# A change to a kernel

A Trainium2 kernel in raw Bass. Each change is traced through the code before it is run; then its result is given, and at the end why.

## The inputs

From the reference program:

~~~python
D_MODEL = 1024
BATCH = 1
SEQ = 128
DEPTH = 1
DEC_BATCH = 1
DEC_SEQ = 256
PAST_LEN = 128
GRID_W = 64
D_CONV = D_MODEL
D_RNN = D_MODEL
N_RNN_HEADS = 8
RNN_HEAD_DIM = D_RNN // N_RNN_HEADS
CONV_MIX_W = 3
CONV_MIX_LEFT = 1
RNN_CONV_W = 4
RNN_CONV_LEFT = 2
RG_C = 8.0
N_GROUPS = 4
EXPERTS_PER_GROUP = 8
N_EXPERTS = N_GROUPS * EXPERTS_PER_GROUP
TOP_K = 2
D_EXPERT = 512
EPS = 1e-6
D_IN = 3 * D_CONV + 2 * D_RNN + 2 * D_MODEL
IN_SPLITS = (D_CONV, 2 * D_CONV, 3 * D_CONV, 3 * D_CONV + D_RNN, 3 * D_CONV + 2 * D_RNN,
             3 * D_CONV + 2 * D_RNN + D_MODEL)
F32 = jnp.float32
kernel_name = 'hybrid_conv_rglru_hmoe_diffusion_step'
~~~

The reference program's inputs, by name, type and shape:

~~~text
x_prompt: float32 [1, 128, 1024]
x_sample: float32 [1, 256, 1024]
state_rnn: float32 [1, 1, 2, 1024]
c: float32 [1, 1024]
c_ctx: float32 [1024]
w_ada: float32 [1, 1024, 6144]
b_ada: float32 [1, 6144]
g_norm1: float32 [1, 1024]
g_norm2: float32 [1, 1024]
w_in: float32 [1, 1024, 7168]
conv_w: float32 [1, 3, 1024]
w_conv_out: float32 [1, 1024, 1024]
rnn_conv_w: float32 [1, 4, 1024]
rnn_conv_b: float32 [1, 1024]
w_gate_a: float32 [1, 2, 8, 128, 128]
b_gate_a: float32 [1, 2, 1024]
w_gate_x: float32 [1, 2, 8, 128, 128]
b_gate_x: float32 [1, 2, 1024]
lam: float32 [1, 2, 1024]
w_rnn_out: float32 [1, 1024, 1024]
w_o: float32 [1, 1024, 1024]
w_router_group: float32 [1, 1024, 4]
b_router_group: float32 [1, 4]
w_router_expert: float32 [1, 1024, 32]
b_router_expert: float32 [1, 32]
w1: float32 [1, 32, 1024, 512]
w3: float32 [1, 32, 1024, 512]
w2: float32 [1, 32, 512, 1024]
g_final: float32 [1024]
~~~

## The kernel

This version passes the check below. Parts that the changes do not touch are left out, as marked.

~~~python
from contextlib import ExitStack
import concourse.bass as bass
from concourse import mybir
F32 = mybir.dt.float32
F32R = mybir.dt.float32r
U32 = mybir.dt.uint32
I32 = mybir.dt.int32
ALU = mybir.AluOpType
ACT = mybir.ActivationFunctionType
AX_X = mybir.AxisListType.X
P = 128
EPS = 1e-6
RG_C = 8.0
GRID_W = 64
def layer_program(nc, x_prompt, x_sample, state_rnn, c, c_ctx, w_ada, b_ada, g_norm1, g_norm2, w_in,
# ... lines 16 to 18 left out
    D = w_o.shape[1]
# ... lines 20 to 22 left out
    TT = T // P
    KD = D // P
# ... lines 25 to 28 left out
    JF = FE // P
    assert NP_TOK == P and D == 1024 and FE == 512 and NS_TOK % GRID_W == 0
    CW = 512
    CT = CW // P
# ... lines 33 to 36 left out
    QUART = KD * CW // 4
    BANKS = 8
# ... lines 39 to 43 left out
    CAP = 64
    OB = 4
    OC = (T - CAP) // OB
    OT = OB * OC
    assert CAP + OT == T
# ... lines 49 to 51 left out
    CVW, RCW, RCB, BGA, BGX, LAM, NPAR = 96, 120, 152, 160, 176, 192, 208
    NPA = 96
    h2_dram = nc.dram_tensor("h2_rows", [T, D], F32).ap()
    oy_dram = nc.dram_tensor("overflow_rows", [NE * OT, D], F32).ap()
# ... lines 56 to 65 left out
    U_COL = {"b": 0, "c": D, "v": 2 * D, "xr": 3 * D, "g": 4 * D, "ma": 5 * D, "mb": 6 * D}
# ... lines 67 to 76 left out
    WO_ON = [("wo", 0, 0), ("wo", 0, 1), ("x1T", 0, 0), ("x1T", 0, 1), ("wo", 1, 0), ("route", 0), ("wo", 1, 1),
             ("rank", 0), ("x1T", 1, 0), ("x1T", 1, 1), ("wo", 2, 0), ("route", 1), ("x1T", 2, 0), ("wo", 2, 1),
             ("rank", 1), ("x1T", 2, 1), ("route", 2), ("rank", 2), ("count",), ("x0",), ("list",)]
# ... lines 80 to 96 left out
                if j > 4:
                    stream.append(("adaC", j - 1))
                chunks.append(("ada", j))
                stream.append(("adaR", j))
    stream += [("adaC", 11)]
    add_chunk("yb", 0)
    stream += [("modT",), ("rc",)]
    add_chunk("yb", 1)
    add_chunk("ya", 0)
    add_chunk("ya", 1)
    stream += [("state",)]
    NSPLIT = len(chunks)
    chunks += [("wo", 0), ("wo", 1)]
    stream += WO_ON
    N_OF = {s: n for n, s in enumerate(stream)}
    C_OF = {s: n for n, s in enumerate(chunks)}
    SPLIT = [n for n in range(NSPLIT) if chunks[n][0] != "ada"]
    NQ = 4 * len(SPLIT)
    N1 = len(chunks)
    PAIRS = NE // 2
    assert len(N_OF) == len(stream) and N1 % SLOTS == 0 and NQ % SUBS == 0
    with ExitStack() as ctx:
        def sb(name, shape, dt=F32):
            return ctx.enter_context(nc.sbuf_tensor(name, shape, dt))
        def sem(name):
            return ctx.enter_context(nc.semaphore(name))
        CHUNK = 4 * KD * CW
        HALF = P // 2
        assert CAP == HALF
        TROWS = 80
        XW, ZW = KD * HALF, JF * HALF
# ... lines 128 to 131 left out
        sizes = {name: -(-size // 32) * 32 for name, size in sizes.items()}
        arena = sb("arena", [P, sum(sizes.values()) // 4])
        base, at = {}, nc.sbuf_base - sum(sizes.values())
        for name, size in sizes.items():
# ... lines 136 to 139 left out
        ring = over("ring", "ring", [P, SLOTS, KD * CW])
        gate_w = over("gate_w", "gw", [P, KD * CW])
        cp = over("cp", "cp", [P, 2 * 4 * CG])
        h_hl = over("h_hl", "ra", [P, 2, KD, T], F32R)
        mod_sb = over("mod_sb", "gw", [P, 3, 2, D])
        x_T = over("x_T", "ra", [P, KD, HALF])
        zT_buf = over("zT_buf", "ra", [P, ZW], offset=4 * XW)
        slot5 = over("slot5", "ra", [P, KD * CW], offset=MHL)
# ... lines 148 to 154 left out
        slot6 = over("slot6", "lru", [P, KD * CW], offset=4 * KD * T)
        slot7 = over("slot7", "lru", [P, KD * CW], offset=4 * KD * T + CHUNK)
        row_junk = over("row_junk", "lru", [P, D], offset=4 * KD * T + 2 * CHUNK)
        assert 4 * KD * T + 2 * CHUNK + 4 * D <= sizes["lru"] + sizes["sub"]
        oh = sb("oh", [P, 2 * TT * 2 * NE + TT * NE + TT * 2 * 2 * CAP])
        pT = sb("pT", [P, NPAR])
        ident = sb("ident", [P, P])
        ones = sb("ones", [P, P])
        before = sb("before", [P, P])
# ... lines 164 to 166 left out
        assert TT * CAP <= 32 * KD
# ... lines 168 to 181 left out
        rank = sb("rank", [P, TT, 2])
        wts = sb("wts", [P, TT, 2])
        slot_f = sb("slot_f", [P, TT, 2])
        lists = sb("lists", [CAP, NE], U32)
        slot_token = sb("slot_token", [P, NE])
        slot_weight = sb("slot_weight", [CAP, NE])
        token_col = sb("token_col", [P, 4])
        weight_col = sb("weight_col", [CAP, 4])
        idx = [sb(f"idx{s}", [CAP, 1], U32) for s in range(2)]
# ... lines 191 to 193 left out
        bank = [ctx.enter_context(nc.psum_tensor(f"bank{i}", [P, 512], F32)) for i in range(BANKS)]
        x_in_rows = xcy[:, 0:TT * D].rearrange("p (t d) -> p t d", t=TT)
# ... lines 196 to 200 left out
        rank_oh = oh[:, 2 * n_oh + TT * NE:2 * n_oh + TT * NE + TT * 2 * 2 * CAP]\
            .rearrange("p (t k c r) -> p t k c r", t=TT, k=2, c=2)
        sel = cvec[:, :, :].rearrange("p k n -> p (k n)")[:, 0:TT * CAP].rearrange("p (t c) -> p t c", t=TT)
        x1_gained = cp[:, 2 * D:3 * D]
# ... lines 205 to 216 left out
        xs = lru[:, 0:TT * D].rearrange("p (t d) -> p t d", t=TT)
        junk = lru[:, TT * D:TT * D + D]
# ... lines 219 to 222 left out
        G2 = cp[:, 0:2 * D].rearrange("p (c d) -> p c d", c=2)
        gfin = cp[:, 2 * D:3 * D]
        gtmp = xrp[:, :, 0:T]
        xrp_f = xrp[:, :, :].rearrange("p b t -> p (b t)")
        wo_tmp = xrp_f[:, 0:CW]
        par_rows = xrp_f[:, 0:2 * P].rearrange("p (j n) -> p j n", j=2)
        ABUF = 4
        arow = xcy[:, 0:ABUF * CW].rearrange("p (s n) -> p s n", s=ABUF)
        arow_late = oh[:, 0:CW]
        mod_rows = xrp_f[0:2 * 4 * KD, CW:CW + P]
        st_sb = xrp_f[0:16, CW + P:CW + 2 * P]
        le = xrp_f[:, CW:CW + TT * NE].rearrange("p (t e) -> p t e", t=TT)
        rank_m = xrp_f[:, 0:2 * NE].rearrange("p (k e) -> p k e", k=2)
        h2 = xcy[:, 0:2 * D].rearrange("p (b d) -> p b d", b=2)
        x1T = xcy[:, 2 * D:3 * D].rearrange("p (k t) -> p k t", k=KD)
        xg = xcy[:, 0:2 * D].rearrange("p (b d) -> p b d", b=2)
        y_hl = over("y_hl", "lru", [P, 2, CW], F32R)
        y_gated = lru[:, D:D + 3 * CW].rearrange("p (b n) -> p b n", b=3)
        last_gated = xcy[:, 0:4 * CW].rearrange("p (b n) -> p b n", b=4)
        token_oh = [over(f"token_oh{s}", "xrp", [P, T], F32R, offset=4 * T * s) for s in range(2)]
        assert 2 * T <= 2 * (TG + 3) and D + 3 * CW + FE <= KD * T
        sil = lru[0:CAP, D + 3 * CW:D + 3 * CW + FE]
        z_rows = xcy[:, 2 * D:2 * D + FE]
        z = z_rows[0:CAP, :].rearrange("t (j p) -> t p j", j=JF)
# ... lines 247 to 251 left out
        oy = slot5[:, 2048:2048 + D]
        olist_f = slot5[0:OC, 2048 + D:2048 + D + OB * NE].bitcast(U32)
        olist = olist_f.rearrange("p (b e) -> p b e", b=OB)
        yg = ring[:, 0:TT, :].rearrange("p b (k d) -> p b k d", k=KD * CW // D)
        o_rows = ring[:, 3, 0:TT * D].rearrange("p (b d) -> p b d", b=TT)
        o_junk = ring[:, 3, TT * D:(TT + 1) * D]
# ... lines 258 to 262 left out
        tile_done = sem("tile_done")
        bank_free = [sem(f"bank_free{s}") for s in range(BANKS)]
# ... lines 265 to 291 left out
        c_ready = sem("c_ready")
        conv_done = sem("conv_done")
        hg_ready = sem("hg_ready")
        merged_ready = sem("merged_ready")
        selectors = sem("selectors")
        gain_ready = sem("norm2_gain_ready")
        mod_out = sem("modulation_out")
        mod_in = [sem(f"modulation_in{v}") for v in range(4)]
        gfin_in = sem("g_final_in")
        state_out = sem("state_out")
        x1_ready = sem("x1_ready")
        h2_ready = sem("h2_ready")
# ... lines 304 to 309 stand in the diff
        both_ready = sem("both_ready")
        wr_ready = sem("router_times_gain")
        places_ready = sem("places_ready")
        step_p = sem("gpsimd_step")
        onehots_ready = sem("onehots_ready")
        weights_ready = sem("weighted_picks_ready")
        weights_done = sem("slot_weights_summed")
        slot_weights = sem("slot_weights_ready")
        token_cols = sem("token_columns")
        weight_cols = sem("weight_columns")
        bias_in = sem("router_bias_in")
        flag_ready = sem("flag_ready")
        idx_ready = sem("idx_ready")
        gathers_begun = sem("gathers_begun")
        xg_in = [sem(f"xg_in{s}") for s in range(2)]
        xg_used = sem("xg_transposed")
        xT_a = sem("x_blocks_by_scalar")
        xT_v = sem("x_blocks_by_vector")
# ... lines 328 to 368 left out
        def wait_tile(eng, name):
            eng.wait_ge(tile_done, N_OF[name] + 1)
        def wait_read(eng, name):
            n = N_OF[name]
            eng.wait_ge(bank_free[n % BANKS], n // BANKS + 1)
# ... lines 374 to 390 left out
        def write_lo(eng, q, done):
            src, pair = quarter(q)
            eng.wait_ge(hi_ready, q + 1)
            eng.tensor_tensor(pair[:, 1], src, pair[:, 0].bitcast(F32), ALU.subtract).then_inc(done, 1)
# ... lines 395 to 401 left out
                    wait_split(eng, SUBS - 1)
                wait_split(eng, 4 * SPLIT.index(n) + 3)
            else:
                wait_tile(eng, ("wo", TT - 1, chunks[n][1]))
        def chunk_src(kind, half):
            if kind == "ada":
                return ada_v[:, :, CW * half:CW * (half + 1)]
            if kind in U_COL:
                a = U_COL[kind] + CW * half
                return win_v[:, :, a:a + CW]
            src = {"ya": wco_v, "yb": wro_v, "wo": wo_v}[kind]
            return src[:, :, CW * half:CW * (half + 1)]
# ... lines 414 to 419 stand in the diff
        IN_RING = (0, 1, 5, 6)
        assert NE % LAP == 0 and 3 * LAP % MSLOTS == 0
        def moe_slot(s, w):
            return (3 * s + w) % MSLOTS
        def wait_weights(eng, i, s, w):
            n = moe_slot(s, w)
            before_moe = N1 // SLOTS if n in IN_RING else 0
            eng.wait_ge(moe_landed[n], 16 * (i * (3 * LAP // MSLOTS) + (3 * s + w) // MSLOTS + 1 + before_moe))
        @block.sync
        def _(eng):
            def rows_of(dst, src, sem_):
                eng.dma_start(dst, src).then_inc(sem_, 16)
# ... lines 432 to 443 left out
            for n, (kind, half) in enumerate(chunks):
# ... lines 445 to 449 left out
                if n == 6:
                    for x, src in enumerate((w_gate_a, w_gate_x)):
# ... lines 452 to 504 left out
            with eng.If(most > CAP):
# ... lines 506 to 519 left out
        def _(eng):
            eng.memset(ident[:, :], 0.0).then_inc(consts, 1)
            eng.memset(ones[:, :], 1.0).then_inc(consts, 1)
            eng.wait_ge(consts, 2)
            eng.affine_select(out=ident[:, :], in_=ident[:, :], compare_op=ALU.not_equal, fill=1.0,
# ... lines 525 to 531 left out
            def gather(e, s):
# ... lines 533 to 535 left out
                eng.indirect_dma_start(out=xg[0:CAP, s, :], out_offset=None, in_=h2_dram[:, :],
                                       in_offset=bass.IndirectOffsetOnAxis(ap=idx[s][:, 0:1], axis=0),
                                       bounds_check=T - 1, oob_is_err=False).then_inc(xg_in[s], 16)
# ... lines 539 to 549 left out
            def times_gain(t, half):
                cols = slice(half * CW, (half + 1) * CW)
# ... lines 552 to 556 left out
            def token_rows(t):
# ... lines 558 to 560 left out
                eng.tensor_scalar(r[:, 50:52], r[:, 46:48], float(NE // 2), float(CAP - 1), ALU.is_ge, ALU.mult)
                then(eng.tensor_scalar(r[:, 52:54], r[:, 52:54], -1.0, None, ALU.add))
                for k in range(2):
                    eng.tensor_scalar(rank_oh[:, t, k, :, :], iota[:, 0:CAP].unsqueeze(1).to_broadcast([P, 2, CAP]),
# ... lines 565 to 574 left out
            wait_read(eng, ("yb", KD - 1))
            eng.wait_ge(mod_in[2], 16)
            times_gain(0, 0)
            times_gain(0, 1)
            times_gain(1, 0)
            token_rows(0)
            times_gain(1, 1)
            times_gain(2, 0)
            token_rows(1)
            times_gain(2, 1)
            token_rows(2)
            wait_read(eng, ("list",))
            eng.wait_ge(flag_ready, 1)
# ... lines 588 to 607 stand in the diff
                    weight_column(i * 4 + s, s)
            eng.wait_ge(added, 6 * (NE - 1))
            for b in range(2, 4):
                eng.wait_ge(gated, 6 * (NE - 1) + b + 1)
                rows = x_rows[:, b // 2, (b % 2) * CW:(b % 2 + 1) * CW]
                eng.tensor_tensor(rows, rows, last_gated[:, b - 2, :], ALU.add).then_inc(added_last, 1)
            eng.wait_ge(flag_ready, 1)
            most = eng.value_load(flag[0:1, 0:1], min_val=0, max_val=T)
            with eng.If(most > CAP):
                eng.wait_ge(o_list, 1)
                with eng.Fori(0, NE) as e:
                    eng.wait_ge(o_end, e + 1)
                    for b in range(OB):
# ... lines 621 to 639 left out
        def _(eng):
            def open_tile(name):
                n = N_OF[name]
                if n >= BANKS:
                    eng.wait_ge(bank_free[n % BANKS], n // BANKS)
                return bank[n % BANKS]
            def transpose_params(j):
                rows = (NPA, NPAR - NPA)[j]
                ps = open_tile(("par", j))
                eng.wait_ge(params_in[j], 16 * (7 if j == 0 else 6))
                eng.transpose(ps[:, 0:rows], par_rows[0:rows, j, :], ident[0:rows, 0:rows])\
                    .then_inc(tile_done, 1)
            def transpose_x(k):
                ps = open_tile(("xT", k))
                eng.wait_ge(xs_ready, TT)
                for t in range(TT):
                    mm = eng.transpose(ps[:, t * P:(t + 1) * P], xs[:, t, k * P:(k + 1) * P], ident[:, :])
                mm.then_inc(tile_done, 1)
            def ada_rows(j):
# ... lines 659 to 665 left out
                mm.then_inc(tile_done, 1)
            def ada_columns(j):
                ps = open_tile(("adaC", j))
                rows = arow[:, j, :] if j < 4 else arow_late
                eng.wait_ge(selectors, 1)
                wait_read(eng, ("adaR", j))
                for m in range(CT):
                    mm = eng.matmul(ps[:, 2 * m:2 * m + 2], rows[:, m * P:(m + 1) * P], selc[:, :],
                                    start=True, stop=True)
                mm.then_inc(tile_done, 1)
            def transpose_mod():
# ... lines 677 to 680 left out
                eng.transpose(ps[0:2 * 4 * KD, 0:P], mod2[:, :, :, :].rearrange("p c v k -> p (c v k)"), ident[:, :])\
                    .then_inc(tile_done, 1)
            def router_constants():
# ... lines 684 to 691 left out
                mm.then_inc(tile_done, 1)
            def first_project(kind, x):
# ... lines 694 to 702 left out
                for m in range(SUBS):
# ... lines 704 to 707 left out
                    mm.then_inc(tile_done, 1)
                project(kind, 0, x, range(SUBS, CT))
            def project(kind, half, x, ms=range(CT), ready=None):
                for m in ms:
                    ps = open_tile((kind, CT * half + m))
                    q = quarter_of(kind, CT * half + m)
                    _, pair = quarter(q)
                    wait_split(eng, q)
                    for k in range(KD):
                        if ready is not None and m == 0:
# ... lines 718 to 722 left out
                    mm.then_inc(tile_done, 1)
            def gates(b):
                for h in (2 * b, 2 * b + 1):
                    eng.wait_ge(xc_ready, h + 1)
                    for d in range(2):
                        for x in range(2):
                            ps = open_tile(("gate", h, d, x))
                            eng.matmul(ps[:, 0:TG], gw[:, x, d, h, :], xc[:, h, :],
                                       start=True, stop=True).then_inc(tile_done, 1)
# ... lines 732 to 735 left out
            for n, item in enumerate(W_IN):
# ... lines 737 to 759 left out
            eng.transpose(ps[0:16, 0:P], stc[:, :], ident[:, :]).then_inc(tile_done, 1)
            def out_rows(t, half, between=()):
# ... lines 762 to 772 left out
                mm.then_inc(tile_done, 1)
            def transpose_x1(t, half):
                ps = open_tile(("x1T", t, half))
                eng.wait_ge(x1_ready, 2 * t + half + 1)
                for m in range(4):
                    k = 4 * half + m
                    mm = eng.transpose(ps[:, m * P:(m + 1) * P], x_rows[:, t, k * P:(k + 1) * P], ident[:, :])
                mm.then_inc(tile_done, 1)
            def route(t):
                ps = open_tile(("route", t))
                eng.wait_ge(wr_ready, 2)
                for k in range(KD):
                    if k % 4 == 0:
                        wait_read(eng, ("x1T", t, k // 4))
# ... lines 787 to 804 stand in the diff
                for u in range(t):
                    eng.matmul(ps[:, 0:NE], ones[:, :], both[:, u, :], start=(u == 0), stop=False)
                eng.matmul(ps[:, 0:NE], before[:, :], both[:, t, :], start=(t == 0), stop=True)\
                    .then_inc(tile_done, 1)
            def count_tokens():
                ps = open_tile(("count",))
                for t in range(TT):
                    mm = eng.matmul(ps[:, 0:NE], ones[:, :], both[:, t, :], start=(t == 0),
                                    stop=(t == TT - 1))
                mm.then_inc(tile_done, 1)
            def list_tokens(ts):
                ps = bank[N_OF[("list",)] % BANKS]
                if ts[0] == 0:
                    open_tile(("list",))
                eng.wait_ge(onehots_ready, ts[-1] + 1)
                eng.wait_ge(places_ready, ts[-1] + 1)
                for t in ts:
                    for k in range(2):
                        mm = eng.matmul(ps[:, 0:NE], rank_oh[:, t, k, :, :].rearrange("p c r -> p (c r)"), tok_oh[:, t, k, :],
                                        start=(t == 0 and k == 0), stop=(t == TT - 1 and k == 1))
                if ts[-1] == TT - 1:
                    mm.then_inc(tile_done, 1)
            def out_with_transposes(t, half, *blocks):
                out_rows(t, half, [("x1T", *b) for b in blocks])
            tile_work = {"x1T": transpose_x1}
            out_rows(0, 0)
            out_rows(0, 1)
            out_with_transposes(1, 0, (0, 0), (0, 1))
            route(0)
            out_rows(1, 1)
            rank_tokens(0)
            out_with_transposes(2, 0, (1, 0), (1, 1))
# ... lines 837 to 862 stand in the diff
                for t in range(TT):
                    for k in range(2):
                        mm = eng.matmul(bank[7][0:CAP, 0:NE], rank_oh[:, t, k, 0, :], pick[:, t, k, :],
                                        start=(t == 0 and k == 0), stop=(t == TT - 1 and k == 1))
                mm.then_inc(weights_done, 1)
            def spread(i, s, e, bs):
                eng.wait_ge(y_lo_done, e + 1)
                eng.wait_ge(onehot_ready, e + 1)
                for b in bs:
                    t, half = b // 2, b % 2
                    if not (isinstance(i, int) and i == 0 and s == 0 and b < 3):
                        eng.wait_ge(gated, e * 6 + (b - 2))
                    elif b == 2:
                        eng.wait_ge(slot_weights, 1)
                    eng.matmul(bank[SPREAD[b % 3]][:, :], token_oh[s % 2][:, t * P:(t + 1) * P], y_hl[:, half, :],
# ... lines 878 to 885 stand in the diff
                w1_k, w3_k = (moe_slots[moe_slot(s, w)].rearrange("p (k n) -> p k n", k=KD) for w in range(2))
                ps = bank[2]
# ... lines 888 to 895 stand in the diff
            def z_times(i, s, e, first):
                eng.wait_ge(zT_in, e + 1)
                if not first:
                    eng.wait_ge(y_lo_done, e)
                wait_weights(eng, i, s, 2)
                w = moe_slots[moe_slot(s, 2)].rearrange("p (j n) -> p j n", j=JF)
                ps = bank[4]
                for j in range(JF):
                    eng.matmul(ps[0:HALF, :], zT_buf[:, j * HALF:(j + 1) * HALF], w[:, j, 0:CW],
                               start=(j == 0), stop=(j == JF - 1))
                    mm = eng.matmul(ps[HALF:P, :], zT_buf[:, j * HALF:(j + 1) * HALF], w[:, j, CW:D],
                                    start=(j == 0), stop=(j == JF - 1))
                mm.then_inc(y_done, 1)
            def transpose_z(e):
                eng.wait_ge(z_ready, e + 1)
                rows = z_rows.rearrange("t (j p) -> t j p", j=JF)
                for j in range(JF):
                    mm = eng.transpose(bank[6][:, j * P:j * P + TROWS], rows[0:TROWS, j, :], ident[0:TROWS, 0:TROWS])
                mm.then_inc(zT_done, 1)
            def expert(i, s, last=False):
                e = i * LAP + s
                first = isinstance(i, int) and i == 0 and s == 0
# ... lines 918 to 924 stand in the diff
                if not last and not first:
                    transpose_rows(e + 1, 1 - s % 2, 16 * (i * (LAP // 2) + (s + 1) // 2 + (1 - s % 2)))
                spread_before(range(3, 6))
                transpose_z(e)
                z_times(i, s, e, first)
# ... lines 930 to 935 stand in the diff
                for s in range(LAP):
                    expert(i, s)
            for s in range(LAP):
                expert(NE // LAP - 1, s, last=(s == LAP - 1))
            spread(NE // LAP - 1, LAP - 1, NE - 1, range(6))
            eng.wait_ge(flag_ready, 1)
            most = eng.value_load(flag[0:1, 0:1], min_val=0, max_val=T)
            with eng.If(most > CAP):
                eng.wait_ge(added, 6 * NE - 2)
                eng.wait_ge(added_last, 2)
                for b in range(OB):
                    for t in range(TT):
                        for k in range(2):
                            eng.wait_ge(o_onehot, (b * TT + t) * 2 + k + 1)
                            mm = eng.matmul(bank[0][0:OC, b * NE:(b + 1) * NE],
# ... lines 951 to 954 left out
                with eng.Fori(0, NE) as e:
                    eng.wait_ge(o_xg_in, e * (16 * OB) + 16 * OB)
                    for b in range(OB):
                        rows = oxg[0:OC, b, :].rearrange("t (p k) -> t k p", k=KD)
                        eng.wait_ge(o_xgT, e * (2 * OB) + 2 * b + 1)
                        for k in range(KD):
                            mm = eng.transpose(bank[k // 4][:, (k % 4) * OC:(k % 4 + 1) * OC],
                                               rows[:, k, :], ident[0:OC, 0:OC])
# ... lines 963 to 966 left out
                    for j in range(JF):
                        eng.wait_ge(o_z, e * JF + j + 1)
                        for m in range(2):
                            w = ring[:, m, :].rearrange("p (k n) -> p k n", k=KD)
                            for k in range(KD):
                                mm = eng.matmul(bank[2 + m][:, 0:OT], w[:, k, j * P:(j + 1) * P],
# ... lines 973 to 977 left out
                    for b in range(OB):
                        eng.wait_ge(o_y, e * (2 * OB) + 2 * b + 1)
                        for half in range(2):
                            for j in range(JF):
                                mm = eng.matmul(bank[4 + half][0:OC, :], oz[:, j, b * OC:(b + 1) * OC],
# ... lines 983 to 986 left out
        def _(eng):
# ... lines 988 to 992 left out
            def tile(name):
                n = N_OF[name]
                eng.wait_ge(tile_done, n + 1)
                return bank[n % BANKS], bank_free[n % BANKS]
            fed = [0]
            def feed(last_q):
                while fed[0] <= min(last_q, NQ - 1):
# ... lines 1000 to 1004 left out
                    eng.activation(pair[:, 0], src, ACT.Copy).then_inc(hi_ready, 1)
                    fed[0] += 1
            def ada_copy(j):
# ... lines 1008 to 1015 left out
                eng.activation(dst, ps[:, :], ACT.Copy).then_inc(free, 1)
# ... lines 1017 to 1042 left out
            for name, number in START[2:]:
                if name == "xT":
                    ps, free = tile(("xT", number))
                    eng.activation(xTr[:, number, :], ps[:, 0:T], ACT.Copy).then_inc(free, 1)
# ... lines 1047 to 1049 left out
            for k in range(KD):
                eng.wait_ge(h_whole, k + 1)
                eng.activation(h_hl[:, 0, k, :], xTr[:, k, :], ACT.Copy).then_inc(act_hi, 1)
# ... lines 1053 to 1055 left out
            def copy_xr(h):
# ... lines 1057 to 1059 left out
                eng.activation(xrp[:, h % 2, 2:2 + NP_TOK], ps[:, 0:NP_TOK], ACT.Copy)
                eng.activation(xrp[:, h % 2, 2 + S0:2 + TG], ps[:, NP_TOK:T], ACT.Copy)\
                    .then_inc(free, 1)
                feed_behind("xr", h)
            def gate_sigmoids(b):
                if b >= 1:
                    eng.wait_ge(batch_done, b)
                for h in (2 * b, 2 * b + 1):
                    for d in range(2):
                        for x, (dst, bias) in enumerate(((r_b, BGA), (i_b, BGX))):
# ... lines 1070 to 1073 left out
            def gate_exps(b):
                for h in (2 * b, 2 * b + 1):
                    for d in range(2):
                        for x in range(2):
                            n = N_OF[("gate", h, d, x)]
                            eng.wait_ge(bank_free[n % BANKS], n // BANKS + 1)
# ... lines 1080 to 1094 left out
            def copy_c(half):
                for m in range(CT):
# ... lines 1097 to 1099 left out
                    eng.activation(cpad[:, m, 1:1 + NP_TOK], ps[:, 0:NP_TOK], ACT.Copy)
                    eng.activation(cpad[:, m, 2 + NP_TOK:].rearrange("p (r q) -> p r q", r=ROWS)[:, :, 0:GRID_W],
                                   ps[:, NP_TOK:T].rearrange("p (r q) -> p r q", r=ROWS), ACT.Copy)\
# ... lines 1103 to 1158 left out
            for kind, dst in (("ma", SA), ("mb", SB)):
                for k in range(KD):
# ... lines 1161 to 1165 left out
                    if kind == "mb":
                        eng.wait_ge(hg_ready, KD)
                        eng.activation(hs_hl[:, 0, k, :], hs[:, k, :], ACT.Copy).then_inc(act_hi, 1)
# ... lines 1169 to 1171 left out
            for k in range(KD):
                feed_behind("yb", k)
                if k == CT - 1:
                    ps, free = tile(("modT",))
                    eng.activation(mod_rows, ps[0:2 * 4 * KD, 0:P], ACT.Copy).then_inc(free, 1)
                    wait_read(eng, ("modT",))
                    eng.dma_start(mod_dram[:, :], mod_rows).then_inc(mod_out, 16)
                if k == 2:
                    for kk in range(KD):
                        wait_read(eng, ("b", kk))
                        eng.activation(h_hl[:, 0, kk, :], ya_in[:, kk, :], ACT.Copy).then_inc(act_hi, 1)
# ... lines 1183 to 1186 left out
            eng.activation(st_sb, ps[0:16, 0:P], ACT.Copy).then_inc(free, 1)
# ... lines 1188 to 1190 left out
            def x1_copy(t, half):
                ps, free = tile(("x1T", t, half))
                if half == 0 and t >= 1:
                    wait_tile(eng, ("route", t - 1))
                eng.activation(x1T[:, 4 * half:4 * half + 4, :].rearrange("p k t -> p (k t)"),
                               ps[:, :], ACT.Copy).then_inc(free, 1)
# ... lines 1197 to 1204 left out
            def store(t):
                eng.wait_ge(h2_ready, t + 1)
                eng.dma_start(h2_dram[t * P:(t + 1) * P, :], h2[:, t % 2, :]).then_inc(h2_out[t], 16)
# ... lines 1208 to 1212 left out
            square(0)
            root(0)
            x1_copy(0, 0)
            x1_copy(0, 1)
            square(1)
            root(1)
            store(0)
            x1_copy(1, 0)
            x1_copy(1, 1)
            store(1)
            x1_copy(2, 0)
            square(2)
# ... lines 1225 to 1238 stand in the diff
                eng.wait_ge(zT_done, e + 1)
                eng.activation(zT_buf[:, :].rearrange("p (j t) -> p j t", j=JF),
                               bank[6][:, :].rearrange("p (j t) -> p j t", j=JF)[:, :, 0:HALF], ACT.Copy)\
                    .then_inc(zT_in, 1)
            def y_hi(i, s, e):
                eng.wait_ge(y_done, e + 1)
                if not (isinstance(i, int) and i == 0 and s == 0):
                    eng.wait_ge(spread_done, e * 6)
                for half in range(2):
                    rows = slice(half * HALF, (half + 1) * HALF)
                    eng.activation(y_hl[rows, half, :], bank[4][rows, :], ACT.Copy).then_inc(y_hi_done, 1)
            def expert(i, s, last=False):
# ... lines 1251 to 1254 left out
                eng.activation(sil, bank[2][HALF:P, :], ACT.Silu).then_inc(silu_done, 1)
                first = isinstance(i, int) and i == 0 and s == 0
                if not last and not first:
# ... lines 1258 to 1260 left out
                if first:
# ... lines 1262 to 1271 left out
            with eng.If(most > CAP):
                with eng.Fori(0, NE) as e:
                    for b in range(OB):
                        eng.wait_ge(o_trans, e * OB + b + 1)
                        eng.activation(oxgT[:, 0:4, b * OC:(b + 1) * OC],
                                       bank[0][:, 0:4 * OC].rearrange("p (k t) -> p k t", k=4),
                                       ACT.Copy).then_inc(o_xgT, 1)
                    for j in range(JF):
                        eng.wait_ge(o_prod, e * (2 * JF) + 2 * j + 1)
                        eng.wait_ge(o_z, e * JF + j + 1)
                        eng.activation(osil, bank[2][:, 0:OT], ACT.Silu).then_inc(o_silu, 1)
                    for b in range(OB):
                        eng.wait_ge(o_down, e * OB + b + 1)
                        eng.activation(oy[0:OC, 0:512], bank[4][0:OC, :], ACT.Copy).then_inc(o_y, 1)
# ... lines 1286 to 1305 left out
        def _(eng):
# ... lines 1307 to 1311 left out
            def tile(name):
                n = N_OF[name]
                eng.wait_ge(tile_done, n + 1)
                return bank[n % BANKS], bank_free[n % BANKS]
# ... lines 1316 to 1318 left out
            def copy_params():
                for j, (a, b) in enumerate(((0, NPA), (NPA, NPAR))):
# ... lines 1321 to 1323 left out
            def mean_square(norm, sl):
                eng.tensor_scalar(stat[:, norm, 1, sl], stat[:, norm, 0, sl], 1.0 / D, EPS,
# ... lines 1326 to 1337 left out
            eng.reduce_sum(selc[:, :], ident[:, :].rearrange("p (g r) -> p r g", g=4)[:, 0:2, :], AX_X)\
# ... lines 1339 to 1365 left out
            def split_lo(x_hl, x, k, count, done):
                eng.wait_ge(act_hi, count)
                eng.tensor_tensor(x_hl[:, 1, k, :], x[:, k, :], x_hl[:, 0, k, :].bitcast(F32), ALU.subtract)\
                    .then_inc(done, 1)
            for k in range(KD + 1):
                if k < KD:
                    wait_read(eng, ("xT", k))
                    for cnd, (a, b) in enumerate(((0, NP_TOK), (NP_TOK, T))):
# ... lines 1374 to 1411 left out
            def gate_inputs(b):
                for h in (2 * b, 2 * b + 1):
                    for d in range(2):
                        n = N_OF[("gate", h, d, 1)]
                        eng.wait_ge(bank_free[n % BANKS], n // BANKS + 1)
# ... lines 1417 to 1442 left out
            def conv_grid(half):
                for m in range(CT):
                    k = CT * half + m
                    n = N_OF[("c", k)]
                    eng.wait_ge(bank_free[n % BANKS], n // BANKS + 1)
# ... lines 1448 to 1453 left out
                    eng.wait_ge(free, N_OF[("v", k)] // BANKS + 1)
# ... lines 1455 to 1479 left out
            def times_gelu(half):
                for m in range(CT):
                    k = CT * half + m
                    n = N_OF[("g", k)]
                    eng.wait_ge(bank_free[n % BANKS], n // BANKS + 1)
# ... lines 1485 to 1548 left out
            def residual(t, half):
                cnd = 0 if t == 0 else 1
                cols = slice(half * CW, (half + 1) * CW)
# ... lines 1552 to 1555 left out
                eng.wait_ge(free, N_OF[("wo", t, half)] // BANKS + 1)
# ... lines 1557 to 1563 left out
            def norm2(t):
                cnd = 0 if t == 0 else 1
                eng.wait_ge(x1_gain, 2 * t + 2)
                if t >= 2:
                    eng.wait_ge(h2_out[t - 2], 16)
                    eng.wait_ge(x0_used, t - 1)
                eng.scalar_tensor_tensor(out=h2[:, t % 2, :], in0=x1_gained,
                                         scalar=stat[:, 1, 0, t:t + 1], in1=B2[:, cnd, :],
                                         op0=ALU.mult, op1=ALU.add).then_inc(h2_ready, 1)
            def choose(t):
                r, u = rt[:, t, :], rti[:, t, :]
                cnd = 0 if t == 0 else 1
                ps, free = tile(("route", t))
# ... lines 1577 to 1581 left out
                wait_read(eng, ("route", t))
# ... lines 1583 to 1601 left out
            def weights(t):
                r = rt[:, t, :]
                eng.wait_ge(texp_ready, t + 1)
                then(eng.tensor_scalar(r[:, 48:49], r[:, 34:35], 1.0, None, ALU.add))
                then(eng.tensor_tensor(r[:, 49:50], r[:, 48:49], r[:, 33:34], ALU.mult))
                then(eng.reciprocal(wts[:, t, 0:1], r[:, 49:50]))
                then(eng.tensor_tensor(wts[:, t, 1:2], wts[:, t, 0:1], r[:, 34:35], ALU.mult))
                for k in range(2):
                    last = eng.tensor_scalar(pick[:, t, k, :], pick[:, t, k, :], wts[:, t, k:k + 1], None, ALU.mult)
                last.then_inc(weights_ready, 1)
            def place(t):
                ps, free = tile(("rank", t))
# ... lines 1614 to 1619 stand in the diff
                ins.then_inc(free, 1)
                wait_read(eng, ("rank", t))
                then(eng.reduce_sum(rank[:, t, :], rank_m[:, :, :], AX_X))
                eng.wait_ge(places_ready, t + 1)
                for k in range(2):
                    last = eng.tensor_scalar(rank_oh[:, t, k, :, :], rank_oh[:, t, k, :, :], rank[:, t, k:k + 1],
                                             None, ALU.is_equal)
                last.then_inc(onehots_ready, 1)
            for v in range(3):
                eng.wait_ge(mod_in[v], 16)
            eng.wait_ge(x_again, 32)
            eng.wait_ge(consts, 6)
            residual(0, 0)
# ... lines 1633 to 1645 left out
            residual(2, 1)
            place(1)
            mean(2)
            over_root(2)
            choose(2)
            norm2(2)
            place(2)
            ps, free = tile(("count",))
            eng.reduce_max(cmax[:, :], ps[:, 0:NE], AX_X).then_inc(free, 1)
            wait_read(eng, ("count",))
            eng.tensor_copy(flag[:, :], cmax[:, :]).then_inc(flag_ready, 1)
            ps, free = tile(("list",))
# ... lines 1658 to 1664 stand in the diff
                eng.wait_ge(token_cols, e + 1)
                if not (isinstance(e, int) and e < 2):
                    eng.wait_ge(spread_done, e * 6 - 6)
                eng.tensor_scalar(token_oh[s % 2][:, :], iota[:, :], token_col[:, s % 4:s % 4 + 1], None, ALU.is_equal)\
                    .then_inc(onehot_ready, 1)
            def y_lo(e):
                for half in range(2):
                    rows, others = (slice(h * HALF, (h + 1) * HALF) for h in (half, 1 - half))
                    eng.wait_ge(y_hi_done, e * 2 + half + 1)
                    last = eng.tensor_tensor(y_hl[others, half, :], bank[4][rows, :], y_hl[rows, half, :].bitcast(F32),
                                             ALU.subtract)
                last.then_inc(y_lo_done, 1)
            def add_spread(i, s, e, bs):
                def gate(b):
# ... lines 1679 to 1682 left out
                    eng.tensor_tensor(y_gated[:, b % 3, :], bank[SPREAD[b % 3]][:, :],
                                      G2[:, 0 if t == 0 else 1, half * CW:(half + 1) * CW], ALU.mult).then_inc(gated, 1)
                def add(b):
# ... lines 1686 to 1689 left out
                    rows = x_rows[:, t, half * CW:(half + 1) * CW]
                    eng.tensor_tensor(rows, rows, y_gated[:, b % 3, :], ALU.add).then_inc(added, 1)
# ... lines 1692 to 1695 left out
            def expert(i, s, last=False):
                e = i * LAP + s
                first = isinstance(i, int) and i == 0 and s == 0
                if not first:
# ... lines 1700 to 1702 left out
                if not first:
                    eng.wait_ge(zT_done, e)
                eng.scalar_tensor_tensor(out=z, in0=bank[2][0:HALF, :].rearrange("t (p j) -> t p j", j=JF),
# ... lines 1706 to 1708 left out
                if not last and not first:
                    rows_copy(e + 1)
                if not first:
# ... lines 1712 to 1714 left out
                if first:
# ... lines 1716 to 1719 left out
            eng.tensor_copy(slot_weight[:, :], bank[7][0:CAP, 0:NE]).then_inc(slot_weights, 1)
# ... lines 1721 to 1728 left out
            def gate_last(b):
# ... lines 1730 to 1734 left out
                eng.tensor_tensor(dst, bank[SPREAD[b % 3]][:, :],
                                  G2[:, 0 if t == 0 else 1, half * CW:(half + 1) * CW], ALU.mult).then_inc(gated, 1)
            def add_last(b):
# ... lines 1738 to 1741 left out
                rows = x_rows[:, t, half * CW:(half + 1) * CW]
                eng.tensor_tensor(rows, rows, part, ALU.add).then_inc(added, 1)
# ... lines 1744 to 1754 left out
            def add_experts(t, w, done, then):
# ... lines 1756 to 1759 left out
                eng.tensor_tensor(x_rows[:, t, :], x_rows[:, t, :], y0, ALU.add).then_inc(done, 1)
            eng.wait_ge(flag_ready, 1)
            most = eng.value_load(flag[0:1, 0:1], min_val=0, max_val=T)
            with eng.If(most > CAP):
                eng.wait_ge(added_last, 2)
                for b in range(OB):
                    for t in range(TT):
                        for k in range(2):
# ... lines 1768 to 1770 left out
                            eng.tensor_scalar(orank[:, b * OC:(b + 1) * OC],
                                              iota[:, CAP + b * OC:CAP + (b + 1) * OC],
                                              rank[:, t, k:k + 1], None, ALU.is_equal)\
                                .then_inc(o_onehot, 1)
                eng.wait_ge(o_table, OB * TT * 2)
                eng.tensor_scalar(olist_f, bank[0][0:OC, 0:OB * NE], float(UNUSED), None, ALU.add).then_inc(o_list, 1)
# ... lines 1777 to 1781 left out
                with eng.Fori(0, NE) as e:
                    for b in range(OB):
                        eng.wait_ge(o_xgT, e * (2 * OB) + 2 * b + 2)
                        eng.tensor_copy(oxgT[:, 4:8, b * OC:(b + 1) * OC],
                                        bank[1][:, 0:4 * OC].rearrange("p (k t) -> p k t", k=4))\
                            .then_inc(o_xgT, 1)
                    for j in range(JF):
                        eng.wait_ge(o_silu, e * JF + j + 1)
                        eng.wait_ge(o_prod, e * (2 * JF) + 2 * j + 2)
                        eng.tensor_tensor(oz[:, j, :], bank[3][:, 0:OT], osil, ALU.mult).then_inc(o_z, 1)
                    for b in range(OB):
                        eng.wait_ge(o_y, e * (2 * OB) + 2 * b + 2)
                        eng.tensor_copy(oy[0:OC, 512:D], bank[5][0:OC, :]).then_inc(o_y, 1)
# ... lines 1795 to 1799 left out
                for t in range(TT):
                    then_o(eng.tensor_scalar(oslot_f[:, t, :], rank[:, t, :], float(CAP), 0.0,
# ... lines 1802 to 1805 left out
                    then_o(eng.scalar_tensor_tensor(out=over_w[:, t, :], in0=rank[:, t, :],
                                                  scalar=float(CAP), in1=wts[:, t, :],
# ... lines 1808 to 1832 left out
def kernel(**inputs):
# ... lines 1834 to 1845 left out
    for i, shape in enumerate(outs):
# ... lines 1847 to 1850 left out
~~~

## The check

Each version is built for the chip and then run in the instruction-level simulator with its race detector on. The run must end, and the outputs must be finite and agree with the reference within bounds. A version can fail by a data race, a semaphore race, a deadlock, NaN or inf, wrong values, a read of memory that it has not written, or a refusal by the build. The simulator fills memory that was never written with NaN and refuses most reads of bytes that still belong to an earlier tile.

## Change 1, to the kernel above

~~~diff
--- before.py
+++ after.py
@@ -304,6 +304,7 @@
         x1_gain = sem("x1_times_gain")
         sel_ready = sem("first_expert_onehots")
         x0_used = sem("first_rows_used")
+        x0_copied = sem("first_rows_copied_by_scalar")
         h2_out = [sem(f"h2_out{t}") for t in range(TT)]
         tops_ready = sem("tops_ready")
         texp_ready = sem("top_exps_ready")
@@ -414,6 +415,7 @@
         def slot_k(n):
             return ring[:, n % SLOTS, :].rearrange("p (k n) -> p k n", k=KD)
         SPREAD = (3, 5, 7)
+        FIRST_T = (4, 5)
         moe_slots = [ring[:, 0, :], ring[:, 1, :], slot5[:, :], slot7[:, :], slot6[:, :], ring[:, 2, :], ring[:, 3, :],
                      gate_w[:, :]]
         moe_landed = [landed[0], landed[1], landed[4], landed[7], landed[6], landed[2], landed[3], landed[5]]
@@ -588,20 +590,20 @@
             for t in range(TT):
                 eng.wait_ge(h2_out[t], 16)
             token_column(0, 0)
+            eng.wait_ge(xg_used, 1)
             gather(1, 1)
             token_column(1, 1)
             eng.wait_ge(slot_weights, 1)
             for e in range(2):
                 weight_column(e, e)
             for e in range(2, 4):
-                if e >= 3:
-                    eng.wait_ge(xg_used, e - 2)
+                eng.wait_ge(xg_used, e - 1)
                 gather(e, e % 2)
                 token_column(e, e)
                 weight_column(e, e)
             with eng.Fori(1, NE // 4) as i:
                 for s in range(4):
-                    eng.wait_ge(xg_used, i * 4 + (s - 2))
+                    eng.wait_ge(xg_used, i * 4 + (s - 1))
                     gather(i * 4 + s, s % 2)
                     eng.wait_ge(z_ready, i * 4 + (s - 3))
                     token_column(i * 4 + s, s)
@@ -787,18 +789,16 @@
                     mm = eng.matmul(ps[:, 0:NG + NE], x1T[:, k, :], wr_gain[:, 0 if t == 0 else 1, k, :],
                                     start=(k == 0), stop=(k == KD - 1))
                 mm.then_inc(tile_done, 1)
-            def first_rows(t, ks=range(KD)):
+            def first_rows(t):
                 ps = bank[N_OF[("x0",)] % BANKS]
-                if t == 0 and ks[0] == 0:
+                if t == 0:
                     open_tile(("x0",))
-                rows = h2[:, t % 2, :].rearrange("t (p k) -> t k p", k=KD)
                 eng.wait_ge(sel_ready, t + 1)
                 eng.wait_ge(h2_ready, t + 1)
-                for k in ks:
-                    mm = eng.matmul(ps[:, k * HALF:(k + 1) * HALF], rows[:, k, :], sel[:, t, :],
-                                    start=(t == 0 and k == 0), stop=(t == TT - 1 and k == KD - 1))
-                if ks[-1] == KD - 1:
-                    mm.then_inc(tile_done if t == TT - 1 else x0_used, 1)
+                for half in range(2):
+                    mm = eng.matmul(ps[half * HALF:(half + 1) * HALF, :], sel[:, t, :], h2[:, t % 2, half * CW:(half + 1) * CW],
+                                    start=(t == 0), stop=(t == TT - 1))
+                mm.then_inc(tile_done if t == TT - 1 else x0_used, 1)
             def rank_tokens(t):
                 ps = open_tile(("rank", t))
                 eng.wait_ge(both_ready, t + 1)
@@ -837,26 +837,29 @@
             route(1)
             out_with_transposes(2, 1, (2, 0))
             rank_tokens(1)
-            first_rows(0, range(0, 4))
             transpose_x1(2, 1)
+            first_rows(0)
             route(2)
-            first_rows(0, range(4, KD))
             first_rows(1)
             list_tokens(range(0, 2))
             rank_tokens(2)
             count_tokens()
             first_rows(2)
-            list_tokens(range(2, 3))
             def banks_read(which):
                 for b in which:
                     uses = (len(stream) - b + BANKS - 1) // BANKS
                     eng.wait_ge(bank_free[b], uses)
             def transpose_rows(e, s, land):
-                eng.wait_ge(xg_in[s], land)
+                if land is not None:
+                    eng.wait_ge(xg_in[s], land)
+                else:
+                    eng.wait_ge(x0_copied, 1)
+                    banks_read((*FIRST_T, N_OF[("x0",)] % BANKS))
+                into = (0, 1) if land is not None else FIRST_T
                 rows = xg[:, s, :].rearrange("t (p k) -> t k p", k=KD)
                 for k in range(KD):
                     b, m = k // 4, k % 4
-                    mm = eng.transpose(bank[b][:, m * P:m * P + TROWS], rows[0:TROWS, k, :], ident[0:TROWS, 0:TROWS])
+                    mm = eng.transpose(bank[into[b]][:, m * P:m * P + TROWS], rows[0:TROWS, k, :], ident[0:TROWS, 0:TROWS])
                 mm.then_inc(xg_used, 1)
             def sum_weights():
                 eng.wait_ge(weights_ready, TT)
@@ -878,8 +881,8 @@
                                start=True, stop=True).then_inc(spread_done, 1)
             def hidden(i, s, e, first, between):
                 eng.wait_ge(xT_a, e + 1)
+                eng.wait_ge(xT_v, e + 1)
                 if not first:
-                    eng.wait_ge(xT_v, e)
                     eng.wait_ge(z_ready, e)
                 wait_weights(eng, i, s, 0)
                 wait_weights(eng, i, s, 1)
@@ -888,8 +891,6 @@
                 for k in range(KD):
                     if k == 3:
                         between()
-                    if first and k == 4:
-                        banks_read((N_OF[("x0",)] % BANKS,))
                     eng.matmul(ps[HALF:P, :], x_T[:, k, :], w1_k[:, k, :], start=(k == 0), stop=(k == KD - 1))
                     mm = eng.matmul(ps[0:HALF, :], x_T[:, k, :], w3_k[:, k, :], start=(k == 0), stop=(k == KD - 1))
                 mm.then_inc(h13_done, 1)
@@ -918,7 +919,7 @@
                 def spread_before(bs):
                     if not first:
                         spread(i if s else i - 1, (s - 1) % LAP, e - 1, bs)
-                hidden(i, s, e, first, lambda: spread_before(range(3)))
+                hidden(i, s, e, first, (lambda: list_tokens(range(2, 3))) if first else (lambda: spread_before(range(3))))
                 if first:
                     banks_read(range(BANKS))
                     sum_weights()
@@ -930,6 +931,7 @@
                 if first:
                     transpose_rows(1, 1, 16)
             banks_read((2,))
+            transpose_rows(0, 1, None)
             for s in range(LAP):
                 expert(0, s)
             with eng.Fori(1, NE // LAP - 1) as i:
@@ -1225,14 +1227,16 @@
             x1_copy(2, 1)
             root(2)
             store(2)
-            ps, free = tile(("x0",))
-            for half, done in enumerate((xT_a, free)):
-                eng.activation(x_T[:, 4 * half:4 * half + 4, :].rearrange("p k t -> p (k t)"),
-                               ps[:, 4 * HALF * half:4 * HALF * (half + 1)], ACT.Copy).then_inc(done, 1)
+            ps, _ = tile(("x0",))
+            eng.wait_ge(h2_out[1], 16)
+            eng.activation(xg[0:CAP, 1, 0:CW], ps[0:HALF, :], ACT.Copy).then_inc(x0_copied, 1)
+            eng.wait_ge(xg_used, 1)
+            eng.activation(x_T[:, 0:4, :], bank[FIRST_T[0]][:, :].rearrange("p (m t) -> p m t", m=4)[:, :, 0:HALF], ACT.Copy)\
+                .then_inc(xT_a, 1)
             for t in range(TT):
                 top_exps(t)
             def rows_copy(e):
-                eng.wait_ge(xg_used, e)
+                eng.wait_ge(xg_used, e + 1)
                 eng.activation(x_T[:, 0:4, :], bank[0][:, :].rearrange("p (m t) -> p m t", m=4)[:, :, 0:HALF], ACT.Copy)\
                     .then_inc(xT_a, 1)
             def zT_copy(e):
@@ -1614,6 +1618,13 @@
                 then(eng.tensor_copy(rt[:, t, 55:56], ps[:, 0:1]))
                 eng.tensor_scalar(sel[:, t, :], iota[:, 0:CAP], rt[:, t, 55:56], both[:, t, 0:1],
                                   ALU.is_equal, ALU.mult).then_inc(sel_ready, 1)
+                if t == TT - 1:
+                    ps0, free0 = tile(("x0",))
+                    eng.wait_ge(h2_out[1], 16)
+                    eng.tensor_copy(xg[0:CAP, 1, CW:D], ps0[HALF:P, :]).then_inc(free0, 1)
+                    eng.wait_ge(xg_used, 1)
+                    eng.tensor_copy(x_T[:, 4:8, :], bank[FIRST_T[1]][:, :].rearrange("p (m t) -> p m t", m=4)[:, :, 0:HALF])\
+                        .then_inc(xT_v, 1)
                 eng.wait_ge(x1_ready, 4 if t == 0 else 2 * TT)
                 for k in range(2):
                     ins = eng.tensor_tensor(rank_m[:, k, :], ps[:, 0:NE], pick[:, t, k, :], ALU.mult)
@@ -1658,7 +1669,7 @@
             eng.tensor_scalar(slot_token[:, :], ps[:, 0:NE], float(UNUSED), None, ALU.add)
             eng.tensor_scalar(lists[:, :], ps[0:CAP, 0:NE], float(UNUSED), None, ALU.add).then_inc(free, 1)
             def rows_copy(e):
-                eng.wait_ge(xg_used, e)
+                eng.wait_ge(xg_used, e + 1)
                 eng.tensor_copy(x_T[:, 4:8, :], bank[1][:, :].rearrange("p (m t) -> p m t", m=4)[:, :, 0:HALF])\
                     .then_inc(xT_v, 1)
             def token_onehot(e, s):
~~~

### Trace

1. The hunks, in order.
- New semaphore `x0_copied`; new constant `FIRST_T = (4, 5)`.
- GpSimd: `xg_used` thresholds rise by one and `gather(1, 1)` gains a wait on `xg_used` 1.
- TensorE `first_rows`: tile x0 now holds token rows, in two partition halves, instead of transposed blocks.
- TensorE order: `first_rows(0)` is whole and follows `transpose_x1(2, 1)`; `list_tokens(range(2, 3))` leaves this place.
- `transpose_rows` gains a `land is None` form that writes banks 4 and 5.
- `hidden`: waits `xT_v >= e + 1` for every expert; the x0 bank wait at k == 4 goes.
- Expert 0's `between` is now `list_tokens(range(2, 3))`; `transpose_rows(0, 1, None)` precedes the experts.
- ScalarE: copies half of x0 to `xg` slot 1, then bank 4 to `x_T[:, 0:4]`; `rows_copy` waits `e + 1`.
- VectorE `place(2)`: copies the other half, then bank 5 to `x_T[:, 4:8]`; `rows_copy` likewise.

2. Which banks hold the last tiles? The visible names give par 2, xT 8, adaR 12, adaC 12, modT and rc 2, seven projections 56, gates 32, ya and yb 16, state 1 and `WO_ON` 21, in all 162. Part of the stream construction is left out, so the count rests on names used elsewhere. Then wo(2,1) is n=154 in bank 2, rank(1) 155 in bank 3, x1T(2,1) 156 in bank 4, route(2) 157 in bank 5, rank(2) 158 in bank 6, count 159 in bank 7, x0 160 in bank 0, list 161 in bank 1. `FIRST_T` thus names banks with finished tiles, and not the open list bank.

3. `first_rows` operands. `sel[:, t, :]` is [128, 64] and the moving operand is [128, 512]. Outputs are bank 0 partitions 0:64 and 64:128, 512 fp32, one bank. Both halves use `start=(t == 0)`. Does the second start wipe the first half's bits? The Trainium skill's PSUM page limits the clearing to the written 32-partition quadrants; the halves own quadrants 0–1 and 2–3. Sums for t=1,2 accumulate properly. For t=0 and 1 `x0_used` is incremented, for t=2 `tile_done`, as the stream numbering needs.

4. Can the new PE order stick? `first_rows(0)` needs bank 0's route(1) read, `sel_ready` 1 and `h2_ready` 1. `transpose_x1(2, 1)` before it needs residual(2,1), which VectorE issues before `place(1)`, `choose(2)` and `norm2(2)`. `norm2(2)` waits `x0_used` 1, from `first_rows(0)`, which needs nothing of tile 2 beyond that transpose. `first_rows(1)` needs `sel_ready` 2 from `place(1)`, printed before `choose(2)`. `first_rows(2)` needs `h2_ready` 3 and `sel_ready` 3; the latter is issued in `place(2)` immediately before the new block. The calls for tiles 0 and 1 before residual(2,1) lie in omitted lines. The printed edges form no cycle.

5. The new VectorE block waits tile x0 (161 in `tile_done`), copies, then waits `xg_used` 1. On PE, between x0 and that increment stand `banks_read((2,))`, `x0_copied` 1 and `banks_read((4, 5, 0))`. Bank 2's final tile is read by residual(2,1). Bank 4 is freed by ScalarE's `x1_copy(2, 1)`, bank 5 by `choose(2)`, bank 0 by `free0` just before the wait: uses are (162-0+7)//8 = 21, and n=160 is the 21st tile of bank 0. `x0_copied` comes from ScalarE after `store(2)`, whose `h2_ready` 3 precedes `place(2)`. Moving list(2) after this point is essential, since its `onehots_ready` 3 comes later in the same `place(2)`; it has indeed moved. The wait closes.

6. Does moving list into `hidden(0)` lock anything? It needs `onehots_ready` 3 and `places_ready` 3. VectorE reaches the former after `xT_v`, and GpSimd produces the latter in `token_rows(2)`, before it waits on list. `hidden(0)` also needs weights of slots 0 and 1; the load waits are partly omitted, and the printed `wait_tile(eng, ("wo", TT - 1, ...))` does not involve list. After `hidden(0)`, `banks_read(range(BANKS))` asks 21 uses of bank 1, the 21st being list, which VectorE frees before expert 0. The open list group in bank 1 is undisturbed, because hidden writes bank 2 and the early transposes 4 and 5.

7. Slot 1 of `xg` is `h2[:, 1]`. Who still reads it when x0 is copied there? The readers are `first_rows(1)`, complete when tile x0 signals because PE completes in order, and `store(1)`, covered by `h2_out[1]` 16 on both writers. `norm2(2)` writes slot 0. ScalarE writes columns 0:512 and VectorE 512:1024, both partitions 0:64, so they are disjoint. The transpose reads 80 rows; rows 64:80 hold h2 tile 1, finite and ordered by `h2_ready`. Their transposed columns 64:80 are skipped by `[:, :, 0:HALF]`.

8. Do the two copies collide in bank 0? ScalarE reads partitions 0:64 and VectorE 64:128. The PSUM page says different quadrants of one bank may be accessed together. Later ScalarE reads bank 4 while VectorE reads bank 5. Each VectorE copy has one PSUM input, and fp32 goes from PSUM to SBUF. Moving partitions 64:128 to 0:64 is no cross-lane arithmetic hazard of a new form: `y_lo` does it too, and the operands start on quadrant boundaries.

9. Values: rows carry feature p*8+k in column order; `"t (p k) -> t k p"` extracts block k, and k//4 selects bank 4 or 5, k%4 the 128-column group. The copies fill `x_T` k=0..3 and 4..7 with 64 tokens each, the form later experts use. Empty ranks give zero rows as before.

10. Counts. Transpose e raises `xg_used` to e+1, so `rows_copy(e)` waits e+1. Gather 1 waits 1 (slot 1's x0 use), gather 2 waits 1, gather 3 waits 2, gather 4 (i=1, s=0) waits 3, gather 31 waits 30: in each case transpose e-2 is done, the previous user of that slot. Gather 2 writes slot 0, whose readers `first_rows(2)` and `store(2)` precede by `xg_used` and `h2_out`. `xg_in` landings are unchanged: expert 1 at 16 in slot 1, expert 2 at 16 in slot 0.

11. `xT_a` and `xT_v` each rise once per expert, so `e + 1` is reached exactly: 1 for expert 0, 32 for expert 31. PE transposes e+1 only after `hidden(e)` has waited both copies, so banks 0 and 1 are not overwritten early. Bank 4's reuse by `z_times` and bank 5's by spread follow those same waits. No increment comes from two engines without order: both final bank 0 frees, route(1) and x0, are VectorE's. ScalarE's bank 0 read is covered separately by `x0_copied`.

12. ScalarE delays `top_exps` until `xg_used` 1. Could VectorE need `texp_ready` sooner? ScalarE already stood behind tile x0, which needs `place(2)`; from there to the count and flag code the printed VectorE lines contain no `weights` call. That closes the loop.

13. The riskiest new access is overwriting `h2` slot 1 with x0, closed by `h2_out[1]` plus tile x0, with GpSimd's `xg_used` 1 keeping the gather away. The largest residue is the omitted sync waits and stream lines. A pass is forecast.

Verdict before the run: it passes the check (chance of passing: 82 in 100).

### Result

The version passed the check. It also gave the right result on a Trainium2 chip.

## Why change 1 passed

A near version deadlocked:

~~~text
DeadlockException: Deadlock detected!
simulate(): machine quiescent with 21 timeline(s) still parked — deadlock:
  core 0 I-172: parked on SemWait { wait: SyncWait { sync_type: semaphore, id: 192, ant_name: Some("hidden_products"), wait_mode: sem_ge_imm, wait_value: Some(1), wait_reg: None }, receive_overhead_ns: 0 }
  core 0 I-3215: parked on SemWait { wait: SyncWait { sync_type: semaphore, id: 114, ant_name: Some("bank_free1"), wait_mode: sem_ge_imm, wait_value: Some(21), wait_reg: None }, receive_overhead_ns: 12 }
[cut]
~~~

From that version to this one:

~~~diff
--- before.py
+++ after.py
@@ -110,5 +110,4 @@
     stream += WO_ON
     N_OF = {s: n for n, s in enumerate(stream)}
-    print({k: v % 8 for k, v in N_OF.items() if k[0] in ("rank","count","x0","list","route")})
     C_OF = {s: n for n, s in enumerate(chunks)}
     SPLIT = [n for n in range(NSPLIT) if chunks[n][0] != "ada"]
@@ -417,4 +416,5 @@
             return ring[:, n % SLOTS, :].rearrange("p (k n) -> p k n", k=KD)
         SPREAD = (3, 5, 7)
+        FIRST_T = (4, 5)
         moe_slots = [ring[:, 0, :], ring[:, 1, :], slot5[:, :], slot7[:, :], slot6[:, :], ring[:, 2, :], ring[:, 3, :],
                      gate_w[:, :]]
@@ -855,9 +855,10 @@
                 else:
                     eng.wait_ge(x0_copied, 1)
-                    banks_read((0, 1, N_OF[("x0",)] % BANKS))
+                    banks_read((*FIRST_T, N_OF[("x0",)] % BANKS))
+                into = (0, 1) if land is not None else FIRST_T
                 rows = xg[:, s, :].rearrange("t (p k) -> t k p", k=KD)
                 for k in range(KD):
                     b, m = k // 4, k % 4
-                    mm = eng.transpose(bank[b][:, m * P:m * P + TROWS], rows[0:TROWS, k, :], ident[0:TROWS, 0:TROWS])
+                    mm = eng.transpose(bank[into[b]][:, m * P:m * P + TROWS], rows[0:TROWS, k, :], ident[0:TROWS, 0:TROWS])
                 mm.then_inc(xg_used, 1)
             def sum_weights():
@@ -1231,5 +1232,5 @@
             eng.activation(xg[0:CAP, 1, 0:CW], ps[0:HALF, :], ACT.Copy).then_inc(x0_copied, 1)
             eng.wait_ge(xg_used, 1)
-            eng.activation(x_T[:, 0:4, :], bank[0][:, :].rearrange("p (m t) -> p m t", m=4)[:, :, 0:HALF], ACT.Copy)\
+            eng.activation(x_T[:, 0:4, :], bank[FIRST_T[0]][:, :].rearrange("p (m t) -> p m t", m=4)[:, :, 0:HALF], ACT.Copy)\
                 .then_inc(xT_a, 1)
             for t in range(TT):
@@ -1623,5 +1624,5 @@
                     eng.tensor_copy(xg[0:CAP, 1, CW:D], ps0[HALF:P, :]).then_inc(free0, 1)
                     eng.wait_ge(xg_used, 1)
-                    eng.tensor_copy(x_T[:, 4:8, :], bank[1][:, :].rearrange("p (m t) -> p m t", m=4)[:, :, 0:HALF])\
+                    eng.tensor_copy(x_T[:, 4:8, :], bank[FIRST_T[1]][:, :].rearrange("p (m t) -> p m t", m=4)[:, :, 0:HALF])\
                         .then_inc(xT_v, 1)
                 eng.wait_ge(x1_ready, 4 if t == 0 else 2 * TT)
~~~

The weak point is expert 0's early transpose. PE must increment `xg_used` before VectorE can leave the new wait in `place(2)`, and `list_tokens(range(2, 3))` now runs only inside expert 0's `hidden`. So that transpose must not depend on tile `("list",)`. The line that keeps it so is `banks_read((*FIRST_T, N_OF[("x0",)] % BANKS))`: banks 4 and 5 end with x1T(2,1) and route(2), bank 0 with x0, whose `free0` comes before VectorE's wait. Their counts are 20, 20 and 21.

The near version had `banks_read((0, 1, N_OF[("x0",)] % BANKS))`. Bank 1's 21st use is list, n=161. I-3215, parked on `bank_free1` at 21, is PE in that call or GpSimd in `wait_read(eng, ("list",))`, which waits for the same count; by the code PE parks there in either case. The increment comes from VectorE's `lists` copy, which stands behind its `xg_used` wait and also needs list matmuls that PE issues later. Both paths lead back to the same PE wait. I-172's wait for `hidden_products` 1 is likely downstream, since `hidden` is never reached.

The deciding rule comes from code and message: an in-order stream must not wait for a count that its own later instruction makes possible. The two new copies of bank 0 read different quadrants, which the Trainium skill's PSUM page allows.

The trace in hindsight. The forecast was right. Steps 2, 5 and 6 decided it: list in bank 1, `FIRST_T` elsewhere, and the waits in `place(2)` closing. The tile total of 162 recounts; the message's 21 for bank 1 agrees with it.

Step 10 is false in "in each case transpose e-2 is done, the previous user of that slot". Gather 1 follows transpose 0, and gather 2 uses slot 0 while transpose 0 reads slot 1; slot 0's earlier readers are `first_rows(2)` and `store(2)`, as its later sentence says. The waits still suffice.

Steps 2, 4, 6 and 12 leaned partly on left-out lines: stream construction, earlier VectorE calls and weight loads. The result settles those doubts for this version, and the chip run gave the right values.

To carry over. When a transpose is moved ahead of unfinished tiles, find each target bank's last tile and check that its matmuls and its read can complete without any instruction behind the new wait.
